# A change to a kernel

A Trainium2 kernel in raw Bass. Each change is traced through the code before it is run; then its result is given, and at the end why.

## The inputs

From the reference program:

~~~python
D_MODEL = 1024
BATCH = 1
SEQ = 512
DEPTH = 2
CHUNK = 64
HEAD_DIM = 64
CONV_WIDTH = 4
ROPE_THETA = 10000.0
EPS = 1e-6
N_BRANCH = 4
LRU_WIDTH = D_MODEL
LRU_BLOCKS = D_MODEL // HEAD_DIM
LRU_BLOCK = LRU_WIDTH // LRU_BLOCKS
LRU_C = 8.0
SSD_WIDTH = D_MODEL
SSD_HEAD_DIM = 64
SSD_HEADS = SSD_WIDTH // SSD_HEAD_DIM
SSD_GROUPS = 2
SSD_STATE = 128
SSD_CONV_CH = SSD_WIDTH + 2 * SSD_GROUPS * SSD_STATE
SWA_HEADS = D_MODEL // HEAD_DIM
SWA_KV_HEADS = 4
SWA_WIDTH = SWA_HEADS * HEAD_DIM
SWA_KV_WIDTH = SWA_KV_HEADS * HEAD_DIM
WINDOW = 128
WINDOW_CHUNKS = WINDOW // CHUNK
DIFF_HEADS = D_MODEL // (2 * HEAD_DIM)
DIFF_WIDTH = DIFF_HEADS * 2 * HEAD_DIM
Q_BLOCK = 128
IN_SIZES = (LRU_WIDTH, LRU_WIDTH,
            SSD_WIDTH, SSD_CONV_CH, SSD_HEADS,
            SWA_WIDTH, SWA_KV_WIDTH, SWA_KV_WIDTH, SWA_WIDTH,
            DIFF_WIDTH, DIFF_WIDTH, DIFF_WIDTH, DIFF_WIDTH,
            N_BRANCH * D_MODEL)
D_IN = sum(IN_SIZES)
~~~

The reference program's inputs, by name, type and shape:

~~~text
x: float32 [1, 512, 1024]
pre_norm_g: float32 [2, 1024]
w_in: float32 [2, 1024, 15376]
b_merge: float32 [2, 4096]
lru_conv_w: float32 [2, 4, 1024]
lru_conv_b: float32 [2, 1024]
lru_w_r: float32 [2, 16, 64, 64]
lru_b_r: float32 [2, 1024]
lru_w_i: float32 [2, 16, 64, 64]
lru_b_i: float32 [2, 1024]
lru_lambda: float32 [2, 1024]
ssd_conv_w: float32 [2, 4, 1536]
ssd_conv_b: float32 [2, 1536]
ssd_dt_bias: float32 [2, 16]
ssd_a_log: float32 [2, 16]
ssd_d: float32 [2, 16]
ssd_norm_g: float32 [2, 1024]
swa_sinks: float32 [2, 16]
diff_lq1: float32 [2, 64]
diff_lk1: float32 [2, 64]
diff_lq2: float32 [2, 64]
diff_lk2: float32 [2, 64]
diff_norm_g: float32 [2, 128]
w_branch: float32 [2, 4, 1024, 1024]
w_out: float32 [2, 1024, 1024]
post_norm_g: float32 [2, 1024]
~~~

## The kernel

This version passes the check below. Parts that the changes do not touch are left out, as marked.

~~~python
import math
from contextlib import ExitStack
import numpy as np
import concourse.bass as bass
from concourse import mybir
F32 = mybir.dt.float32
F16 = mybir.dt.float16
BF16 = mybir.dt.bfloat16
ACT = mybir.ActivationFunctionType
ALU = mybir.AluOpType
AX = mybir.AxisListType.X
P = 128
D = 1024
S = 512
L = 2
KT = D // P
ST = S // P
HD = 64
# ... lines 19 to 31 left out
PANELS = []
# ... lines 33 to 54 left out
SLOT = {(k, i): p for p, (k, i, _, _) in enumerate(PANELS)}
# ... lines 56 to 62 left out
SSD_SLOT = [16, 17, 18, 19, 21, 22, 23, 24]
SSD_END = {20: 0, 25: 1}
TURN_OF = {SLOT[("conv", _i)] + (2 if _i == 8 else 1): _i for _i in (8, 0, 2, 4, 6)}
SWA0 = SLOT[("qc", 0)] + 3
DIFF0 = SLOT[("qd", 0)] + 5
DIFF_END = {DIFF0 + 4 * h + 4: h for h in range(4)}
CONV_SLOTS = [p for p in range(NP) if PANELS[p][0] in ("xa", "conv")]
GATES_AT = 2
SCAN_SLOT = {(SLOT[("vc", 0)] if _j == 3 else SLOT[("ga", _j)] + 2): _j for _j in range(4)}
# ... lines 72 to 89 stand in the diff
}
ENTERED_BY_PARTS = {"xn_T", "h_hi", "h_lo"}
def at(name, n, layer):
    return (layer - (name in ENTERED_BY_PARTS)) * PER_LAYER[name] + n
# ... lines 94 to 120 left out
def gate_uses(tile):
    return sum(PANELS[t // 2][0] in ("ga", "z", "gc", "gd") for t in range(tile + 1))
def conv_tiles(p):
# ... lines 124 to 130 stand in the diff
def program(nc, x, w_in, w_branch, w_out, w_r, w_i, cols_a, cols_b, rows, post_g, consts, out):
    ctx = ExitStack()
    with ctx:
        def sb(name, shape, dt=F32):
            return ctx.enter_context(nc.sbuf_tensor(name, shape, dt))
        xres = sb("xres", [P, ST, D])
        hT = sb("hT", [P, 2, KT, S], F16)
        M = sb("M", [P, 8, S])
        ys = sb("ys", [P, 2, 4096])
        X = sb("X", [P, 11264])
        Y = sb("Y", [P, 8416])
        stage = sb("stage", [P, NS, KT, PW])
        wsp = sb("wsp", [P, NB, 2, KT, PW], F16)
        G = sb("G", [P, 2, S])
        T = sb("T", [P, 1024])
        K = sb("K", [P, K_KEPT])
        rowp = sb("rowp", [P, R_N])
# ... lines 148 to 161 stand in the diff
        Y_HI = [half(0, 0), half(1, 0)]
        Y_LO = [half(0, 1), half(1, 1)]
        cbuf, rbuf, wbuf, abuf = (M[:, 2 * i:2 * i + 2, :] for i in range(4))
        lru_mem = ys[:, 1, :].rearrange("p (t s) -> p t s", s=S)
        vbuf, gbuf, hbuf = (lru_mem[:, 2 * i:2 * i + 2, :] for i in range(3))
        BT = X[:, 0:1024].rearrange("p (g s) -> p g s", g=2)
        CT = X[:, 1024:2048].rearrange("p (g s) -> p g s", g=2)
        Bseq = X[:, 2048:3072].rearrange("p (c n) -> p c n", c=ST)
# ... lines 170 to 186 left out
        kC, kloC = stacked(Y[:, 0:1024]), stacked(Y[:, 1024:2048])
        vC = Y[:, 2048:3072].rearrange("p (c n) -> p c n", c=ST)
        vE = Y[:, 7168:8192].rearrange("p (c n) -> p c n", c=ST)
        qC = [Y[:, 3072 + 1024 * b:4096 + 1024 * b].bitcast(F16).rearrange("p (u c t n) -> p t u c n", u=2, c=8, t=2) for b in range(2)]
        qC_chunks = [Y[:, 3072 + 1024 * b:4096 + 1024 * b].bitcast(F16).rearrange("p (u c n) -> p u c n", u=2, c=8) for b in range(2)]
        gC = [Y[:, 5120 + 1024 * b:6144 + 1024 * b].rearrange("p (u s) -> p u s", u=2) for b in range(2)]
# ... lines 193 to 199 stand in the diff
        dtv, dta, cs, ecs, dend, cdec = (Y[:, 7296 + 64 * i:7360 + 64 * i].rearrange("p (c j) -> p c j", c=ST) for i in range(6))
# ... lines 201 to 207 stand in the diff
        dO = Y[:, 4096:5120].rearrange("p (n e) -> p n e", n=8)
        dy = Y[:, 5120:6144].rearrange("p (u s) -> p u s", u=2)
        dsq = Y[:, 8192:8320].bitcast(BF16).rearrange("p (e n) -> p e n", e=2)
        pg = Y[:, 0:1024]
        Mseq = M[:, :, :].rearrange("p a b -> p (a b)").rearrange("p (s n) -> p s n", s=ST)
        rowsA, rowsB = X[0:A_N, 8192:8192 + P], X[0:B_N, 8192 + P:8192 + 2 * P]
        wo = X[:, 0:8192].bitcast(F16).rearrange("p (h k n) -> p h k n", h=2, k=KT)
# ... lines 215 to 235 left out
        names = ["cols_in", "first_in", "step_in", "second_in", "rows_in", "first_turned", "first_cols", "first_hi",
                 "first_lo", "first_par", "xn_ready", "stored", "wbd_zero", "wbd_in", "post_in", "load0", "load1",
                 "hi_done", "lo_done", "tile_done", "act_free", "dve_free", "gate_ready", "act_chain", "dve_chain",
                 "pool_chain", "xn_T", "h_hi", "h_lo", "dt_raw", "sp_in", "sp_exp", "dta_ready", "cs_done",
                 "cs_ready", "dec_ready", "lru_par", "conv_first", "lru_gates", "lru_a", "lru_v", "lru_w", "lru_a2",
                 "lru_vv", "lru_ww", "lru_beta", "lru_bw", "lru_y", "y_hi", "y_lo", "conv_tanh", "conv_silu",
                 "xt_done", "xt_read", "rope_dma", "rope_sin", "rope_done", "rope_hi", "rope_lo", "rope_stack",
                 "ssd_tri", "ssd_x", "ssd_g", "ssd_exp", "ssd_mt", "ssd_y", "ssd_read", "ssd_out", "ssd_st",
# ... lines 244 to 252 stand in the diff
            if p < OUT0:
                return wsp[:, p % NB, h]
            return wo[:, h, :, PW * (p - OUT0):PW * (p - OUT0) + PW]
# ... lines 256 to 322 left out
        def turned_lo(dve, layer, last):
            for k in range(KT):
                dve.wait_ge(s["h_hi"], at("h_hi", KT * last + k + 1, layer))
                tokens = late if last else early
                dve.scalar_tensor_tensor(out=hT[:, 1, k, tokens], in0=turned_at(k, last), scalar=colA[:, A_G + k:A_G + k + 1],
                                         in1=hT[:, 0, k, tokens], op0=ALU.mult, op1=ALU.subtract).then_inc(s["h_lo"], 1)
# ... lines 329 to 331 left out
        def _(sp):
# ... lines 333 to 340 left out
            sp.dma_start(Y[:, 0:K_N - K_KEPT], consts[:, K_KEPT:K_N]).then_inc(s["masks_in"], 16)
            sp.dma_start(K[:, K_COS:K_KEPT], consts[:, K_COS:K_KEPT]).then_inc(s["tables_in"], 16)
            def one_layer(layer, nxt):
# ... lines 344 to 349 left out
                sp.wait_ge(s["wbd_zero"], at("wbd_zero", 1, layer))
                for r, w in enumerate((w_r, w_i)):
                    for o in range(2):
# ... lines 353 to 360 stand in the diff
                        sp.wait_ge(s["rope_lo"], at("rope_lo", 2 * rope_index(p - 4) + 2, layer))
                        for t, (own, other) in enumerate(((slice(0, HD), slice(HD, P)), (slice(HD, P), slice(0, HD)))):
                            if kind == "kc":
# ... lines 364 to 383 left out
                else:
# ... lines 385 to 388 left out
                    sp.wait_ge(s["stored"], 32 * ST)
# ... lines 390 to 392 left out
        def _(pe):
            pe.wait_ge(s["consts_in"], 16)
            start_tensor(pe, 0)
            def one_layer(layer, nxt):
                def mm(o, a, b, start, stop):
                    return pe.matmul(o, a, b, start=start, stop=stop, skip_group_check=True)
                def wait_bank(tile):
                    if tile < 4 and layer > 0:
                        pe.wait_ge(s["dve_free"], at("dve_free", dve_frees(2 * NP - 4 + tile), layer - 1))
                    if tile >= 4:
                        if freed_by_vector(tile - 4):
                            pe.wait_ge(s["dve_free"], at("dve_free", dve_frees(tile - 4), layer))
# ... lines 405 to 431 left out
                def tile_product(p, u):
# ... lines 433 to 439 left out
                    if p - 1 in DIFF_END:
                        pe.wait_ge(s["df_y"], at("df_y", 2 * DIFF_END[p - 1] + u + 1, layer))
# ... lines 442 to 473 left out
                def before(p):
                    if p in SSD_SLOT:
# ... lines 476 to 480 left out
                        if q > 0:
                            pe.wait_ge(s["ssd_read"], at("ssd_read", q, layer))
                            pe.wait_ge(s["ssd_st"], at("ssd_st", q - (q > 3), layer))
                        if q == 4:
# ... lines 485 to 497 stand in the diff
                            pe.wait_ge(s["sw_n"], at("sw_n", n + 1, layer))
                            if n >= 2:
                                pe.wait_ge(s["sw_y"], at("sw_y", n - 1, layer))
# ... lines 501 to 529 left out
                    if DIFF0 <= p < DIFF0 + 16:
                        for e in range(2):
# ... lines 532 to 537 left out
                            if n >= 2:
                                pe.wait_ge(s["df_or"], at("df_or", n - 1, layer))
# ... lines 540 to 545 left out
                            last.then_inc(s["df_s"], 1)
                def between(p):
                    if p == 0:
# ... lines 549 to 555 left out
                        last.then_inc(s["dt_raw"], 1)
                    if p == SUMS_IN:
                        pe.wait_ge(s["lru_v"], at("lru_v", 2, layer))
                        pe.wait_ge(s["lru_w"], at("lru_w", 2, layer))
# ... lines 560 to 566 stand in the diff
                        pe.wait_ge(s["ssd_mt"], at("ssd_mt", q + 1, layer))
                        pe.wait_ge(s["ssd_x"], at("ssd_x", q + 1, layer))
                        for j in range(8):
                            mm(PS[:, 4, HD * j:HD * j + HD], est[:, j, :], xdt[:, j, :], True, True)
                        if c > 0:
                            pe.wait_ge(s["ssd_st"], at("ssd_st", 3 * g + c, layer))
                            last = mm(PS[:, 6, :], CT[:, g, c * P:c * P + P], state.rearrange("p j n -> p (j n)"), True, True)
                        if c < 3:
                            last = mm(PS[:, 5, :], Bseq[:, c, g * P:g * P + P], xw.rearrange("p j n -> p (j n)"), True, True)
                        last.then_inc(s["ssd_out"], 1)
# ... lines 577 to 597 left out
                def gates(p):
                    if p > 0 and PANELS[p - 1][0] == "ga":
                        for u in range(2):
                            t = 2 * PANELS[p - 1][1] + u
                            if t == 0:
                                pe.wait_ge(s["wbd_in"], at("wbd_in", 64, layer))
                                pe.wait_ge(s["dt_raw"], at("dt_raw", 1, layer))
# ... lines 605 to 610 stand in the diff
                            pe.wait_ge(s["dve_free"], at("dve_free", dve_frees(2 * SLOT[("xa", t // 2)] + u), layer))
                            mm(PS[:, 4 + 2 * u, :], wbd[:, t, 0, :], cbuf[:, u, :], True, True)
                            mm(PS[:, 5 + 2 * u, :], wbd[:, t, 1, :], cbuf[:, u, :], True, True).then_inc(s["lru_gates"], 1)
                def middle(p):
                    if p in TURN_OF:
                        i = TURN_OF[p]
                        for u in range(2):
                            n = [8, 0, 2, 4, 6].index(i) * 2 + u
                            pe.wait_ge(s["conv_silu"], at("conv_silu", conv_tiles(SLOT[("conv", i)]) - 8 + 1 + u, layer))
# ... lines 620 to 623 left out
                            if p in SSD_SLOT and u == 0:
                                pe.wait_ge(s["ssd_st"], at("ssd_st", SSD_SLOT.index(p) + 1, layer))
# ... lines 626 to 629 left out
                    if p in SSD_END:
                        g = SSD_END[p]
                        pe.wait_ge(s["ssd_norm"], at("ssd_norm", g + 1, layer))
# ... lines 633 to 743 left out
        def _(act):
# ... lines 745 to 766 left out
            def one_layer(layer, nxt):
                def link(ins):
                    chain[0] += 1
                    ins.then_inc(s["act_chain"], 1)
                    act.wait_ge(s["act_chain"], chain[0])
# ... lines 772 to 780 left out
                def evacuate(p, u):
# ... lines 782 to 785 left out
                    if kind in ("ga", "z", "gc", "gd", "mg"):
                        n = gate_writes(tile)
                        if n >= 2:
                            act.wait_ge(s["dve_free"], at("dve_free", dve_frees(gate_user(n - 2)), layer))
# ... lines 790 to 821 left out
                    elif kind == "out":
                        square = 3072 + S * (2 * i + u)
                        act.activation(Y[:, square:square + S], bank, ACT.Square, accum_out=part[:, i, u:u + 1]).then_inc(s["out_sq"], 1)
                def square(g, c):
                    act.wait_ge(s["ssd_y"], at("ssd_y", 4 * g + c + 1, layer))
                    link(act.activation(squares, z[g][:, c, :], ACT.Square, accum_out=gss[:, c:c + 1]))
# ... lines 828 to 838 stand in the diff
                def exponentials(p):
                    if DIFF0 <= p < DIFF0 + 16:
                        for e in range(2):
# ... lines 842 to 844 left out
                            act.activation(dE[:, e, 0, 0:nk], PS[:, 4 + 2 * e, 0:nk], ACT.Exp, bias=dm[:, e, 0:1], accum_out=dsum[:, e, 0:1])
# ... lines 846 to 856 left out
                def before(p):
                    if p in SCAN_SLOT:
                        for u in range(2):
                            t = 2 * SCAN_SLOT[p] + u
                            act.wait_ge(s["lru_y"], at("lru_y", t + 1, layer))
                            copy(Y_HI[0][:, t, :], hbuf[:, u, :]).then_inc(s["y_hi"], 1)
                    if p > 0 and PANELS[p - 1][0] == "ga":
                        j = PANELS[p - 1][1]
                        act.wait_ge(s["lru_par"], at("lru_par", 1, layer))
                        for u in range(2):
                            t = 2 * j + u
                            act.wait_ge(s["lru_gates"], at("lru_gates", t + 1, layer))
# ... lines 869 to 877 left out
                    if p > 0 and PANELS[p - 1][0] == "conv":
                        for u in range(2):
                            n = conv_tiles(p - 1) + u
                            act.wait_ge(s["dve_free"], at("dve_free", dve_frees(2 * (p - 1) + u), layer))
# ... lines 882 to 884 left out
                    if SWA0 <= p < SWA0 + 8:
                        for e in range(2):
# ... lines 887 to 891 left out
                            act.activation(sd[:, e], sd[:, e], ACT.Exp).then_inc(s["sw_e"], 1)
                    if p in DIFF_END:
                        mean = dss[:, DIFF_END[p] % 2]
                        act.wait_ge(s["df_or"], at("df_or", 8 * DIFF_END[p] + 8, layer))
                        act.activation(mean, mean, ACT.Sqrt, scale=1.0 / P, bias=eps).then_inc(s["df_sq"], 1)
                def between(p):
# ... lines 898 to 901 left out
                    if p == 0:
                        act.wait_ge(s["sp_in"], at("sp_in", 1, layer))
                        link(act.activation(ea, rowp[:, R_AL:R_AL + 16], ACT.Exp))
                        act.activation(spw[:, 2, :], spw[:, 1, :], ACT.Exp).then_inc(s["sp_exp"], 1)
# ... lines 906 to 908 left out
                    if p == MIXES_IN:
                        act.wait_ge(s["lam_e"], at("lam_e", 1, layer))
                        act.activation(lsum, lsum, ACT.Exp).then_inc(s["lam_e"], 1)
                    if p == SUMS_IN:
                        act.wait_ge(s["cs_done"], at("cs_done", 1, layer))
                        act.wait_ge(s["cs_ready"], at("cs_ready", 1, layer))
# ... lines 915 to 926 left out
                def middle(p):
                    if p - 1 in DIFF_END:
                        h2 = DIFF_END[p - 1]
                        for u in range(2):
                            act.wait_ge(s["df_y"], at("df_y", 2 * h2 + u + 1, layer))
                            if h2 == 0 and u == 0:
                                act.wait_ge(s["tile_done"], at("tile_done", 2 * (SLOT[("br", 7)] + 1), layer))
# ... lines 934 to 956 left out
                    if DIFF0 <= p < DIFF0 + 16:
                        for e in range(2):
# ... lines 959 to 961 left out
                            if n >= 2:
                                act.wait_ge(s["df_or"], at("df_or", n - 1, layer))
                            act.activation(dsq[:, e], PS[:, 5 + 2 * e, 0:P], ACT.Square, accum_out=dss[:, (n // 8) % 2, n % 8:n % 8 + 1])\
                                .then_inc(s["df_or"], 1)
                def rotated_hi(p):
# ... lines 967 to 970 left out
                    if kind in ("qd", "kd") and i >= 2:
                        act.wait_ge(s["df_s"], at("df_s", 8 * (i - 1), layer))
                    if kind == "qc" and i == 0:
                        act.wait_ge(s["ssd_out"], at("ssd_out", 8, layer))
                    act.wait_ge(s["rope_done"], at("rope_done", rope_index(p - 1) + 1, layer))
                    for t in range(2):
                        copy(dst[HD * t:HD * t + HD, t], by_chunks(kind, rcos[HD * t:HD * t + HD])).then_inc(s["rope_hi"], 1)
                def after(p):
                    if SWA0 < p <= SWA0 + 8:
                        for e in range(2):
# ... lines 981 to 983 left out
                            if n == 0:
                                act.wait_ge(s["tile_done"], at("tile_done", 2 * (SLOT[("br", 3)] + 1), layer))
                            copy(Y_HI[0][:, 2 * j:2 * j + 2, i * P:i * P + P], sy[:, e]).then_inc(s["y_hi"], 1)
                    if PANELS[p][0] == "br" and PANELS[p][1] >= 12:
                        i = PANELS[p][1] - 12
                        for u in range(2):
                            act.wait_ge(s["m_acc"], at("m_acc", 16 + 2 * i + u + 1, layer))
                            if i == 0 and u == 0:
                                act.wait_ge(s["tile_done"], at("tile_done", 2 * (SLOT[("br", 11)] + 1), layer))
                            copy(Y_HI[0][:, 2 * i + u, :], M[:, 2 * i + u, :], 1.0 / P).then_inc(s["m_hi"], 1)
                for p in range(NP):
# ... lines 995 to 1007 left out
                    if p >= OUT0:
# ... lines 1009 to 1011 left out
                        if nxt:
                            act.wait_ge(s["x_new"], at("x_new", q + 1, layer))
                            link(act.activation(ys[:, 1, D * q:D * q + D], xres[:, q, :], ACT.Square, accum_out=nss[:, q:q + 1]))
                            act.activation(nss[:, q:q + 1], nss[:, q:q + 1], ACT.Sqrt, scale=1.0 / D, bias=eps).then_inc(s["pre_ss"], 1)
# ... lines 1016 to 1025 left out
        def _(dve):
# ... lines 1027 to 1038 left out
            for k in range(KT):
                dve.wait_ge(s["whole_hi"], k + 1)
                dve.scalar_tensor_tensor(out=hT[:, 1, k, :], in0=whole_at(k), scalar=colA[:, A_G + k:A_G + k + 1],
                                         in1=hT[:, 0, k, :], op0=ALU.mult, op1=ALU.subtract).then_inc(s["whole_lo"], 1)
            dve.wait_ge(s["first_hi"], at("first_hi", 2, 0))
            low_half(dve, dtws, dtw).then_inc(s["first_lo"], 1)
# ... lines 1045 to 1053 stand in the diff
                    chain[0] += 1
                    ins.then_inc(s["dve_chain"], 1)
                    dve.wait_ge(s["dve_chain"], chain[0])
                def stt(o, a, c, b, op0, op1):
                    return dve.scalar_tensor_tensor(out=o, in0=a, scalar=c, in1=b, op0=op0, op1=op1)
                def tt(o, a, b, op):
                    return dve.tensor_tensor(o, a, b, op)
                def split_lo(n):
                    p = LOADS[n]
                    dve.wait_ge(s["hi_done"], at("hi_done", n, layer))
                    stt(split_part(p, 1), stage[:, n % NS], WS, split_part(p, 0), ALU.mult, ALU.subtract).then_inc(s["lo_done"], 1)
                def convolve(u, bank, taps, col, step):
# ... lines 1066 to 1068 left out
                    stt(cbuf[:, u, 3:S], bank[:, 0:S - 3], taps[:, col:col + 1], cbuf[:, u, 3:S], ALU.mult, ALU.add).then_inc(s["dve_free"], 1)
                def evacuate(p, u):
# ... lines 1071 to 1073 left out
                    if kind in ("ga", "z", "gc", "gd"):
# ... lines 1075 to 1084 left out
                        stt(dst, g, 1.0, b, ALU.add, ALU.mult).then_inc(s["dve_free"], 1)
                    elif kind in ("xa", "conv"):
# ... lines 1087 to 1091 left out
                        dve.wait_ge(s["dve_free"], at("dve_free", dve_frees(tile), layer))
                    elif kind == "br":
# ... lines 1094 to 1102 left out
                        stt(dst, G[:, u], 1.0, bank, ALU.add, ALU.mult).then_inc(s["dve_free"], 1)
# ... lines 1104 to 1129 left out
                def scores_in(p):
# ... lines 1131 to 1142 left out
                    if DIFF0 <= p < DIFF0 + 16:
                        for e in range(2):
                            n = 2 * (p - DIFF0) + e
                            nk = (n % 4 + 1) * P
                            dve.wait_ge(s["df_s"], at("df_s", n + 1, layer))
# ... lines 1148 to 1203 left out
                def local_gated(p):
                    if SWA0 < p <= SWA0 + 8:
                        for e in range(2):
# ... lines 1207 to 1209 left out
                            if n % 4 == 0:
                                dve.wait_ge(s["dve_free"], at("dve_free", dve_frees(2 * SLOT[("gc", j)] + 1), layer))
# ... lines 1212 to 1215 left out
                def scans(p):
                    if p in SCAN_SLOT:
                        for u in range(2):
# ... lines 1219 to 1223 left out
                            stt(hbuf[:, u, :], hbuf[:, u, :], 1.0 / 256, gbuf[:, u, :], ALU.mult, ALU.mult).then_inc(s["lru_y"], 1)
                def between(p):
                    if p == 0:
                        dve.wait_ge(s["rows_in"], at("rows_in", 16, layer))
                        dve.wait_ge(s["dt_raw"], at("dt_raw", 1, layer))
# ... lines 1229 to 1234 left out
                        stt(dta, dtv, -1.0, ea.unsqueeze(1).to_broadcast([P, ST, 16]), ALU.mult, ALU.mult).then_inc(s["dta_ready"], 1)
# ... lines 1236 to 1238 left out
                    if p == MIXES_IN:
                        prod = spw[:, 8:10, :].rearrange("p i n -> p (i n)")[:, 0:128].rearrange("p (i n) -> p i n", i=2)
                        lq = rowp[:, R_LQ:R_LQ + 256].rearrange("p (i t n) -> p i t n", i=2, t=2)
                        dve.wait_ge(s["dta_ready"], at("dta_ready", 1, layer))
# ... lines 1243 to 1249 left out
                        for t in range(2):
                            own = slice(HD * t, HD * t + HD)
                            sinks = rowp[:, R_SINK:R_SINK + 16].rearrange("p (h t) -> p h t", t=2)
                            link(dve.tensor_copy(sinkP[own], sinks[own, :, t]))
                    if p == SUMS_IN:
                        dve.wait_ge(s["cs_done"], at("cs_done", 1, layer))
# ... lines 1256 to 1264 stand in the diff
                        yf = yt.rearrange("p j n -> p (j n)")
                        dve.wait_ge(s["ssd_out"], at("ssd_out", q + 1, layer))
                        if c == 0:
                            dve.tensor_copy(state.rearrange("p j n -> p (j n)"), PS[:, 5, :]).then_inc(s["ssd_st"], 1)
                        elif c < 3:
                            link(tt(state, state, cdec[:, c, 8 * g:8 * g + 8].unsqueeze(2).to_broadcast([P, 8, HD]), ALU.mult))
                            tt(state.rearrange("p j n -> p (j n)"), state.rearrange("p j n -> p (j n)"), PS[:, 5, :], ALU.add)\
                                .then_inc(s["ssd_st"], 1)
# ... lines 1273 to 1275 left out
                        tt(yf, yf, PS[:, 4, :], ALU.add).then_inc(s["ssd_read"], 1)
                        dve.wait_ge(s["ssd_read"], at("ssd_read", q + 1, layer))
                        if c > 0:
                            link(tt(yf, yf, inter[:, :, :].rearrange("p j n -> p (j n)"), ALU.add))
                        tt(z[g][:, c, :], z[g][:, c, :], yf, ALU.mult).then_inc(s["ssd_y"], 1)
                def middle(p):
# ... lines 1282 to 1288 left out
                    if p in DIFF_END:
                        h2 = DIFF_END[p]
                        for u in range(2):
# ... lines 1292 to 1294 left out
                            stt(dy[:, u, :], PS[:, (2 * p + 2 + u) % 4, :], ng2, gD[h2 % 2][:, u, :], ALU.mult, ALU.mult).then_inc(s["df_y"], 1)
                    if not (DIFF0 <= p < DIFF0 + 16 or SWA0 <= p < SWA0 + 8):
                        rotated(p)
                def rotated(p):
                    if p > 0 and PANELS[p - 1][0] in ROTATED:
                        n = rope_index(p - 1)
                        dve.wait_ge(s["rope_sin"], at("rope_sin", n + 1, layer))
                        tt(rcos, rcos, rswap, ALU.add).then_inc(s["rope_done"], 1)
                def head_norm(p):
                    if p in DIFF_END:
                        h2 = DIFF_END[p]
                        dve.wait_ge(s["df_sq"], at("df_sq", h2 + 1, layer))
                        link(dve.reciprocal(drs, dss[:, h2 % 2]))
                        tt(dO, dO, drs.unsqueeze(2).to_broadcast([P, 8, P]), ALU.mult).then_inc(s["df_n"], 1)
# ... lines 1309 to 1315 left out
                for p in range(NP):
# ... lines 1317 to 1336 left out
                    if p >= OUT0:
# ... lines 1338 to 1342 left out
                        def gained(u):
                            half_q = slice(S * u, S * u + S)
                            tt(Mseq[:, q, half_q], PS[:, (2 * p + u) % 4], pg[:, half_q], ALU.mult).then_inc(s["dve_free"], 1)
# ... lines 1346 to 1348 left out
                        tt(ss[:, q:q + 1], part[:, q, 0:1], part[:, q, 1:2], ALU.add).then_inc(s["fin_sum"], 1)
                        gained(1)
                        dve.wait_ge(s["dve_free"], at("dve_free", dve_frees(2 * p + 1), layer))
# ... lines 1352 to 1358 left out
                        if nxt:
                            stt(xres[:, q, :], Mseq[:, q, :], rin[:, q:q + 1], xres[:, q, :], ALU.mult, ALU.add).then_inc(s["x_new"], 1)
                            dve.wait_ge(s["pre_ss"], at("pre_ss", q + 1, layer))
# ... lines 1362 to 1373 left out
        def _(pool):
            def one_layer(layer, nxt):
                def tt(o, a, b, op):
                    return pool.tensor_tensor(o, a, b, op)
                def rope(p):
                    n = rope_index(p)
                    if n == 0:
# ... lines 1381 to 1397 stand in the diff
                    pool.wait_ge(s["rope_hi"], at("rope_hi", 2 * n + 2, layer))
                    if kind in ("qc", "qd"):
                        pool.wait_ge(s["rope_stack"], at("rope_stack", stacked_after(n - 1), layer))
                    hi = {"kc": kC, "qc": qC[i % 2], "qd": qD[i % 2], "kd": kD[i % 2]}[kind]
                    for t in range(2):
                        own = slice(HD * t, HD * t + HD)
                        dst = {"kc": kloC[own, t], "qc": rlo[own], "qd": rlo[own], "kd": kloD[i % 2][own, t]}[kind]
                        tt(by_chunks(kind, dst), by_chunks(kind, rcos[own]), hi[own, t], ALU.subtract).then_inc(s["rope_lo"], 1)
# ... lines 1406 to 1409 left out
                for p in range(NP):
                    if p > 0 and PANELS[p - 1][0] == "ga":
                        j = PANELS[p - 1][1]
                        pool.wait_ge(s["lru_beta"], at("lru_beta", j + 1, layer))
                        for u in range(2):
                            t = 2 * j + u
                            pool.wait_ge(s["lru_ww"], at("lru_ww", t + 1, layer))
                            tt(wbuf[:, u, :], wbuf[:, u, :], vbuf[:, u, :], ALU.mult).then_inc(s["lru_bw"], 1)
                    if p in SSD_SLOT:
                        q = SSD_SLOT.index(p)
                        g, c = divmod(q, 4)
                        if q > 0:
                            pool.wait_ge(s["ssd_out"], at("ssd_out", q, layer))
                            pool.wait_ge(s["ssd_y"], at("ssd_y", q, layer))
                        if c == 0:
                            pool.wait_ge(s["xt_read"], at("xt_read", 6 + 4 * g, layer))
                            pool.wait_ge(s["dec_ready"], at("dec_ready", 1, layer))
                            pool.wait_ge(s["dta_ready"], at("dta_ready", 1, layer))
                        xv = xs[g][:, c, :].rearrange("p (j n) -> p j n", j=8)
                        def head(v):
                            return v.unsqueeze(2).to_broadcast([P, 8, HD])
                        hs = slice(8 * g, 8 * g + 8)
                        tt(xdt, xv, head(dtv[:, c, hs]), ALU.mult).then_inc(s["pool_chain"], 1)
                        tt(yt, xv, head(rowp[:, R_D + 8 * g:R_D + 8 * g + 8]), ALU.mult)
# ... lines 1434 to 1442 stand in the diff
                    if p in SCAN_SLOT:
                        for u in range(2):
                            t = 2 * SCAN_SLOT[p] + u
                            pool.wait_ge(s["y_hi"], at("y_hi", t + 1, layer))
                            tt(Y_LO[0][:, t, :], hbuf[:, u, :], Y_HI[0][:, t, :], ALU.subtract).then_inc(s["y_lo"], 1)
                    if p == SWA0 - 1:
                        pool.wait_ge(s["ssd_T"], at("ssd_T", 8, layer))
                        pool.wait_ge(s["act_free"], at("act_free", act_frees(2 * SLOT[("vc", 0)] + 1), layer))
                        pool.tensor_copy(vE[0:HD], vC[0:HD]).then_inc(s["sw_vE"], 1)
                        pool.wait_ge(s["sw_vE"], at("sw_vE", 1, layer))
                        pool.tensor_copy(vE[HD:P, 1:ST], vC[HD:P, 0:ST - 1]).then_inc(s["sw_vE"], 1)
                        pool.wait_ge(s["sw_vE"], at("sw_vE", 2, layer))
                        pool.tensor_copy(vE[HD:P, 0], vC[HD:P, 0]).then_inc(s["sw_vE"], 1)
                        pool.wait_ge(s["sw_vE"], at("sw_vE", 3, layer))
                    if SWA0 < p <= SWA0 + 8:
                        for e in range(2):
# ... lines 1459 to 1461 left out
                            tt(Y_LO[0][:, 2 * j:2 * j + 2, i * P:i * P + P], sy[:, e], Y_HI[0][:, 2 * j:2 * j + 2, i * P:i * P + P],
                               ALU.subtract).then_inc(s["y_lo"], 1)
                    if p - 1 in DIFF_END:
                        h2 = DIFF_END[p - 1]
                        for u in range(2):
                            pool.wait_ge(s["y_hi"], at("y_hi", 24 + 2 * h2 + u + 1, layer))
                            tt(Y_LO[1][:, 2 * h2 + u, :], dy[:, u, :], Y_HI[1][:, 2 * h2 + u, :], ALU.subtract).then_inc(s["y_lo"], 1)
                    if PANELS[p][0] == "br" and PANELS[p][1] >= 4:
                        i = PANELS[p][1]
                        for u in range(2):
                            pool.wait_ge(s["dve_free"], at("dve_free", dve_frees(2 * p + u), layer))
                            t = 2 * (i % 4) + u
                            tt(M[:, t, :], M[:, t, :], T[:, S * u:S * u + S], ALU.add).then_inc(s["m_acc"], 1)
# ... lines 1475 to 1479 left out
def by_chunks(kind, v):
    return v.rearrange("p u (c n) -> p u c n", n=HD) if kind == "qc" else v
def rope_index(p):
    return sum(PANELS[q][0] in ROTATED for q in range(p))
def shape_constants():
    k = np.zeros((P, K_N), np.float32)
# ... lines 1486 to 1492 stand in the diff
    k[:, K_COS:K_COS + S] = np.cos(ang)
    k[:, K_SIN:K_SIN + S] = np.sin(ang) * np.where(i % HD < 32, -1, 1)[:, None]
    for b in (0, HD):
        k[b, K_ML:K_ML + HD] = 1
        k[b + 1, K_ML + HD:K_ML + P] = 1
        k[b, K_MR:K_MR + HD] = NEG
        k[b, K_MR + 192:K_MR + 256] = NEG
# ... lines 1500 to 1525 left out
~~~

## The check

Each version is built for the chip and then run in the instruction-level simulator with its race detector on. The run must end, and the outputs must be finite and agree with the reference within bounds. A version can fail by a data race, a semaphore race, a deadlock, NaN or inf, wrong values, a read of memory that it has not written, or a refusal by the build. The simulator fills memory that was never written with NaN and refuses most reads of bytes that still belong to an earlier tile.

## Change 1, to the kernel above

~~~diff
--- before.py
+++ after.py
@@ -72,18 +72,21 @@
 LOCAL_OUT_AT = 8
 HEADS_AT = 14
 SUMS_IN = SLOT[("ga", 1)]
+ROWS_OUT_AT = SUMS_IN + 5
+ROWS_IN_AT = {SLOT[("vc", 0)] + 1: 0, SLOT[("vc", 0)] + 3: 1}
+ROWS_IN_AT.update({SSD_SLOT[_q] + 3: _q + 2 for _q in range(6)})
 MIXES_IN = SLOT[("ga", 2)]
 PER_LAYER = {
     "act_free": 68, "cols_in": 32, "conv_first": 20, "conv_silu": 12, "conv_tanh": 12, "cs_done": 1, "cs_ready": 1,
     "dec_ready": 1, "df_T": 32, "df_Tr": 32, "df_a": 32, "df_e": 32, "df_m": 32, "df_n": 4, "df_nT": 8, "df_o": 32,
-    "df_or": 32, "df_s": 32, "df_sq": 4, "df_y": 8, "dt_raw": 1, "dta16_ready": 1, "dta_ready": 1, "dve_free": 92,
+    "df_or": 32, "df_s": 32, "df_sq": 4, "df_y": 8, "dt_raw": 1, "cs_rows": 1, "rows_out": 16, "seg_in0": 64, "seg_in1": 64, "dta_ready": 1, "dve_free": 92,
     "fin_ss": 4, "fin_sum": 4, "first_cols": 2, "first_hi": 2, "first_in": 16, "first_lo": 2, "first_par": 3,
     "first_turned": 1, "gate_ready": 32, "h_hi": 16, "h_lo": 16, "hi_done": 79, "lam_e": 2, "lo_done": 79,
     "load0": 624, "lru_a2": 8, "lru_beta": 4, "lru_bw": 8, "lru_gates": 8, "lru_par": 1, "lru_v": 8, "lru_vv": 8,
     "lru_w": 8, "lru_ww": 8, "lru_y": 8, "m_acc": 24, "m_hi": 8, "m_lo": 8, "out_sq": 8, "pool_chain": 8,
     "post_in": 16, "pre_ss": 4, "rope_dma": 832, "rope_done": 13, "rope_hi": 26, "rope_lo": 26, "rope_sin": 13,
     "rope_stack": 576, "rows_in": 16, "second_in": 16, "sp_exp": 1, "sp_in": 1, "ssd_T": 8, "ssd_exp": 8, "ssd_g": 8,
-    "ssd_mt": 8, "ssd_norm": 2, "ssd_out": 8, "ssd_read": 8, "ssd_ss": 2, "ssd_st": 6, "ssd_tri": 16, "ssd_x": 8,
+    "ssd_mt": 8, "ssd_norm": 2, "ssd_out": 8, "ssd_read": 8, "ssd_ss": 2, "ssd_st": 6, "ssd_tri": 8, "ssd_diff": 8, "ssd_x": 8,
     "ssd_y": 8, "step_in": 16, "sw_T": 16, "sw_Ta": 16, "sw_e": 16, "sw_m": 16, "sw_n": 16, "sw_o": 16, "sw_s": 16,
     "sw_vE": 3, "sw_y": 16, "tile_done": 160, "wbd_in": 64, "wbd_zero": 1, "x_new": 4, "xn_T": 16, "xn_ready": 4,
     "xt_done": 10, "xt_read": 10, "y_hi": 32, "y_lo": 32, "yb_hi": 8, "yb_lo": 8,
@@ -124,7 +127,7 @@
     return 2 * sum(q < p for q in CONV_SLOTS)
 K_ID, K_TRI, K_ONES, K_COS, K_SIN = 0, 128, 256, 384, 896
 K_KEPT = 1408
-K_STRICT, K_ML, K_MR, K_N = 1408, 1536, 1664, 1920
+K_ML, K_MR, K_N = 1408, 1536, 1792
 A_G, A_BM, A_CW, A_CB, A_BR, A_BI, A_LAM, A_N = 0, 8, 40, 72, 80, 88, 96, 104
 B_CW, B_CB, B_NG, B_DG, B_N = 0, 48, 60, 68, 69
 R_DTB, R_AL, R_D, R_SINK, R_LQ, R_LI, R_N = 0, 16, 32, 48, 64, 320, 322
@@ -148,14 +151,13 @@
         colA = sb("colA", [P, A_N])
         halfA = sb("halfA", [P, A_N])
         masks = sb("masks", [P, 3 * P], BF16)
-        tris = sb("tris", [P, 2 * P], F16)
         colB = sb("colB", [P, B_N])
         small = sb("small", [P, 141])
         taps = sb("taps", [P, 80])
+        sums = nc.dram_tensor("sums", (L, HD, P), F32, kind="Internal").ap()
         PS = ctx.enter_context(nc.psum_tensor("PS", [P, 8, 512], F32))
         ident, tri, ones = (K[:, a:a + P] for a in (K_ID, K_TRI, K_ONES))
         maskQ, maskK = masks[:, 0:P], masks[:, P:3 * P]
-        strict16, tri16 = tris[:, 0:P], tris[:, P:2 * P]
         cosT, sinT = K[:, K_COS:K_COS + S], K[:, K_SIN:K_SIN + S]
         def half(b, part):
             return ys[:, b, 2048 * part:2048 * part + 2048].bitcast(F16).rearrange("p (t s) -> p t s", s=S)
@@ -193,7 +195,7 @@
         wbd = Y[:, 3072:5120].rearrange("p (t r n) -> p t r n", t=8, r=2)
         dtw = Y[:, 2048:2176].rearrange("p (k n) -> p k n", k=KT)
         dtws = Y[:, 2176:2304].bitcast(F16).rearrange("p (h k n) -> p h k n", h=2, k=KT)
-        dtri = Y[:, 3072:4096].bitcast(F16).rearrange("p (h j l) -> p h j l", h=2, j=8)
+        seg = [Y[:, 3072:4096].rearrange("p (j l) -> p j l", j=8), M[:, 6:8, :].rearrange("p u (j l) -> p (u j) l", j=4)]
         est = Y[:, 4096:5120].rearrange("p (j l) -> p j l", j=8)
         xdt, xw, state, yt = (Y[:, 5120 + 512 * i:5632 + 512 * i].rearrange("p (j n) -> p j n", j=8) for i in range(4))
         gm = Y[:, 7168:7296]
@@ -201,7 +203,7 @@
         spw = Y[:, 7680:8400].rearrange("p (i n) -> p i n", n=72)
         ea = Y[:, 8400:8416]
         inter = Y[:, 7680:8192].rearrange("p (j n) -> p j n", j=8)
-        dta16 = cs.rearrange("p c j -> p (c j)").bitcast(F16).rearrange("p (h c j) -> p h c j", h=2, c=ST)
+        csT = Y[0:HD, 7680:7808]
         dE = Y[:, 0:2048].rearrange("p (e t n) -> p e t n", e=2, t=2)
         dA = Y[:, 2048:3072].rearrange("p (e n) -> p e n", e=2)
         dPT = Y[:, 3072:4096].rearrange("p (e n) -> p e n", e=2)
@@ -244,9 +246,10 @@
                  "ssd_ss", "ssd_norm", "ssd_T", "yb_hi", "yb_lo", "sw_vE", "sw_s", "sw_m", "sw_e", "sw_n", "sw_T",
                  "sw_Ta", "sw_o", "sw_y", "lam_e", "df_s", "df_m", "df_e", "df_a", "df_T", "df_Tr", "df_o", "df_or",
                  "df_sq", "df_n", "df_nT", "df_y", "m_acc", "m_hi", "m_lo", "out_sq", "fin_sum", "fin_ss", "x_new",
-                 "pre_ss", "dta16_ready"]
+                 "pre_ss", "cs_rows", "rows_out", "seg_in0", "seg_in1", "ssd_diff"]
         s = {n: ctx.enter_context(nc.semaphore(n)) for n in kept + names}
         load = [s["load0"], s["load1"]]
+        seg_in = [s["seg_in0"], s["seg_in1"]]
         x_in = [s["x_in0"], s["x_in1"], s["x_in2"], s["x_in3"]]
         early, late = slice(0, 3 * P), slice(3 * P, S)
         def split_part(p, h):
@@ -353,8 +356,24 @@
                         sp.dma_start(wbd[HD * o:HD * o + HD, :, r, HD * o:HD * o + HD],
                                      w[layer:layer + 1].rearrange("a (t o) i j -> o i (a t) j", o=2)[o])\
                             .then_inc(s["wbd_in"], 16)
+                def load_rows_of_sums(q):
+                    g, c = divmod(q, 4)
+                    if q == 0:
+                        sp.wait_ge(s["rows_out"], at("rows_out", 16, layer))
+                        sp.wait_ge(s["lru_gates"], at("lru_gates", 8, layer))
+                    if q == 1:
+                        sp.wait_ge(s["lru_y"], at("lru_y", 8, layer))
+                    if q >= 2:
+                        sp.wait_ge(s["ssd_exp"], at("ssd_exp", q - 1, layer))
+                    row = 16 * c + 8 * g
+                    sp.dma_start(seg[q % 2], sums[layer:layer + 1, row:row + 8, :].to_broadcast([P, 8, P])).then_inc(seg_in[q % 2], 16)
                 for p in range(2, NP):
                     load_panel(p)
+                    if p == ROWS_OUT_AT:
+                        sp.wait_ge(s["cs_rows"], at("cs_rows", 1, layer))
+                        sp.dma_start(sums[layer], csT).then_inc(s["rows_out"], 16)
+                    if p in ROWS_IN_AT:
+                        load_rows_of_sums(ROWS_IN_AT[p])
                     if p >= 4 and PANELS[p - 4][0] in ROTATED:
                         kind, i = PANELS[p - 4][0:2]
                         sp.wait_ge(s["rope_hi"], at("rope_hi", 2 * rope_index(p - 4) + 2, layer))
@@ -485,13 +504,7 @@
                             pe.wait_ge(s["yb_hi"], at("yb_hi", 4, layer))
                             pe.wait_ge(s["yb_lo"], at("yb_lo", 4, layer))
                         pe.wait_ge(s["xt_read"], at("xt_read", transposed_before(p), layer))
-                        mm(PS[:, 4, 0:P], BT[:, g, c * P:c * P + P], CT[:, g, c * P:c * P + P], True, True)
-                        pe.wait_ge(s["ssd_tri"], at("ssd_tri", 2 * q + 2, layer))
-                        for h in range(2):
-                            for part16 in range(2):
-                                last = mm(PS[:, 5 + h, :], strict16, dtri[:, part16, 4 * h:4 * h + 4, :].rearrange("p j l -> p (j l)"),
-                                          part16 == 0, part16 == 1)
-                        last.then_inc(s["ssd_g"], 1)
+                        mm(PS[:, 4, 0:P], BT[:, g, c * P:c * P + P], CT[:, g, c * P:c * P + P], True, True).then_inc(s["ssd_g"], 1)
                     if SWA0 < p <= SWA0 + 8:
                         for e in range(2):
                             n = 2 * (p - 1 - SWA0) + e
@@ -560,7 +573,8 @@
                         pe.wait_ge(s["dta_ready"], at("dta_ready", 1, layer))
                         d = dta.rearrange("p c j -> p (c j)")
                         mm(PS[:, 5, 0:64], tri, d, True, True)
-                        mm(PS[:, 6, 0:64], ones, d, True, True).then_inc(s["cs_done"], 1)
+                        mm(PS[:, 6, 0:64], ones, d, True, True)
+                        mm(PS[0:HD, 7, 0:P], d, tri, True, True).then_inc(s["cs_done"], 1)
                     if p in SSD_SLOT:
                         q = SSD_SLOT.index(p)
                         g, c = divmod(q, 4)
@@ -605,6 +619,7 @@
                                 pe.wait_ge(s["dta_ready"], at("dta_ready", 1, layer))
                             if t == 2:
                                 pe.wait_ge(s["dec_ready"], at("dec_ready", 1, layer))
+                                pe.wait_ge(s["cs_rows"], at("cs_rows", 1, layer))
                             if t >= 2:
                                 pe.wait_ge(s["lru_w"], at("lru_w", t - 1, layer))
                                 pe.wait_ge(s["lru_v"], at("lru_v", t - 1, layer))
@@ -828,11 +843,10 @@
                 def decays(p):
                     if p in SSD_SLOT:
                         q = SSD_SLOT.index(p)
-                        act.wait_ge(s["ssd_g"], at("ssd_g", q + 1, layer))
+                        act.wait_ge(s["ssd_tri"], at("ssd_tri", q + 1, layer))
                         if q > 0:
                             act.wait_ge(s["ssd_out"], at("ssd_out", q, layer))
-                        act.activation(est.rearrange("p j l -> p (j l)"), PS[:, 5:7, :].rearrange("p b n -> p (b n)"), ACT.Exp)\
-                            .then_inc(s["ssd_exp"], 1)
+                        act.activation(est, seg[q % 2], ACT.Exp).then_inc(s["ssd_exp"], 1)
                     if p in SSD_END:
                         square(SSD_END[p], ST - 1)
                         act.activation(gss, gss, ACT.Sqrt, scale=1.0 / (512 * P * P), bias=eps).then_inc(s["ssd_ss"], 1)
@@ -1045,9 +1059,7 @@
             second_vector(dve, 0)
             dve.wait_ge(s["masks_in"], 16)
             dve.wait_ge(s["consts_in"], 16)
-            dve.tensor_copy(strict16, Y[:, 0:P])
-            dve.tensor_copy(masks[:, :], Y[:, P:4 * P])
-            dve.tensor_copy(tri16, tri).then_inc(s["tables_cast"], 1)
+            dve.tensor_copy(masks[:, :], Y[:, 0:3 * P]).then_inc(s["tables_cast"], 1)
             chain = [0]
             def one_layer(layer, nxt):
                 def link(ins):
@@ -1256,9 +1268,7 @@
                         link(dve.tensor_copy(cs.rearrange("p c j -> p (c j)"), PS[:, 5, 0:64]))
                         tt(dend.rearrange("p c j -> p (c j)"), PS[:, 6, 0:64], cs.rearrange("p c j -> p (c j)"), ALU.subtract)\
                             .then_inc(s["cs_ready"], 1)
-                        dve.wait_ge(s["cs_ready"], at("cs_ready", 1, layer))
-                        link(dve.tensor_copy(dta16[:, 0], dta))
-                        tt(dta16[:, 1], dta, dta16[:, 0], ALU.subtract).then_inc(s["dta16_ready"], 1)
+                        dve.tensor_copy(csT, PS[0:HD, 7, 0:P]).then_inc(s["cs_rows"], 1)
                     if p in SSD_SLOT:
                         q = SSD_SLOT.index(p)
                         g, c = divmod(q, 4)
@@ -1381,17 +1391,15 @@
                         pool.wait_ge(s["tables_in"], 16)
                     pool.wait_ge(s["rope_dma"], at("rope_dma", 64 * (n + 1), layer))
                     tt(rswap, rswap, sinT.unsqueeze(1).to_broadcast([P, 2, S]), ALU.mult).then_inc(s["rope_sin"], 1)
-                def triangle(q):
+                def segments(q):
                     g, c = divmod(q, 4)
+                    here = cs[:, c, 8 * g:8 * g + 8].unsqueeze(2).to_broadcast([P, 8, P])
                     if q == 0:
-                        pool.wait_ge(s["dta16_ready"], at("dta16_ready", 1, layer))
-                        pool.wait_ge(s["lru_gates"], at("lru_gates", 8, layer))
-                    else:
-                        pool.wait_ge(s["ssd_g"], at("ssd_g", q, layer))
-                    for part16 in range(2):
-                        tt(dtri[:, part16], tri16.unsqueeze(1).to_broadcast([P, 8, P]),
-                           dta16[:, part16, c, 8 * g:8 * g + 8].unsqueeze(2).to_broadcast([P, 8, P]), ALU.mult)\
-                            .then_inc(s["ssd_tri"], 1)
+                        pool.wait_ge(s["cs_ready"], at("cs_ready", 1, layer))
+                    pool.wait_ge(seg_in[q % 2], at("seg_in0", 16 * (q // 2 + 1), layer))
+                    tt(seg[q % 2], seg[q % 2], here, ALU.subtract).then_inc(s["ssd_diff"], 1)
+                    pool.wait_ge(s["ssd_diff"], at("ssd_diff", q + 1, layer))
+                    tt(seg[q % 2], seg[q % 2], tri.unsqueeze(1).to_broadcast([P, 8, P]), ALU.mult).then_inc(s["ssd_tri"], 1)
                 def rotated_lo(p):
                     kind, i = PANELS[p][0:2]
                     n = rope_index(p)
@@ -1434,9 +1442,9 @@
                         pool.wait_ge(s["pool_chain"], at("pool_chain", q + 1, layer))
                         tt(xw, xdt, head(dend[:, c, hs]), ALU.mult).then_inc(s["ssd_x"], 1)
                         if q < 7:
-                            triangle(q + 1)
+                            segments(q + 1)
                     if p + 1 == SSD_SLOT[0]:
-                        triangle(0)
+                        segments(0)
                     if p > 0 and PANELS[p - 1][0] in ROTATED:
                         rope(p - 1)
                         rotated_lo(p - 1)
@@ -1486,7 +1494,6 @@
     i = np.arange(P)
     k[:, K_ID:K_ID + P] = np.eye(P)
     k[:, K_TRI:K_TRI + P] = i[:, None] <= i[None, :]
-    k[:, K_STRICT:K_STRICT + P] = i[:, None] > i[None, :]
     k[:, K_ONES:K_ONES + P] = 1
     inv = (1.0 / (np.float32(10000.0) ** (np.arange(0, HD, 2, dtype=np.float32) / HD))).astype(np.float32)
     ang = (np.arange(S, dtype=np.float32)[None, :] * inv[i % 32][:, None]).astype(np.float32)
~~~

### Trace

1. The hunks, in order.
 - Constants: `ROWS_OUT_AT`, `ROWS_IN_AT`; `PER_LAYER` gains `cs_rows` 1, `rows_out` 16, `seg_in0/1` 64, `ssd_diff` 8; `ssd_tri` goes from 16 to 8; `dta16_ready` goes.
 - `K_STRICT` goes; `K_ML`, `K_MR`, `K_N` become 1408, 1536, 1792.
 - `tris` goes; DRAM `sums` (2, 64, 128) comes.
 - `dtri` becomes `seg`: `Y[:, 3072:4096]` and `M[:, 6:8]`.
 - `dta16` (over `cs`) becomes `csT = Y[0:64, 7680:7808]`.
 - Semaphore names change: one out, five in.
 - SP: one DMA out, eight broadcast DMAs back per layer.
 - PE: strict matmuls and the `ssd_tri` wait go; a third sums matmul enters bank 7; gates wait for `cs_rows`.
 - ACT: `est` comes from `seg` in SBUF.
 - DVE: mask casts shift; `csT` copy replaces the `dta16` split.
 - Pool: `triangle` becomes `segments`.
 - `shape_constants` drops the strict table.

2. Arithmetic. Before, `strict16.T @ (tri*dta)` gave the sum of dta over m < k <= l, which is cs[l] - cs[m] for m <= l and 0 elsewhere. Now `mm(PS[0:HD, 7, 0:P], d, tri)` is d.T @ tri: [64,128], row 16c+j, column l, the running sum. `row = 16 * c + 8 * g` picks the eight heads; q=5 gives g=1, c=1, row 24; q=7 gives row 56, ending at 64. Partition m of `seg` then holds cs[l], `here` subtracts cs[m], and the multiply by `tri` (m <= l) zeroes the rest. For m > l a finite number times 0 gives 0, as before, so the exponential sees no overflow there. Values agree.

3. Constants. The DMA fills `Y[:, 0:384]` from columns 1408:1792, and `masks` copies `Y[:, 0:3 * P]`, ML then MR. 128 + 256 = 384. This closes.

4. Bank 7 at `SUMS_IN`. Could a gate result still be there? PE first waits for `lru_v` 2 and `lru_w` 2, the consumers of tiles 0 and 1; tile 1 used banks 6 and 7. Also `dta_ready` is waited for. The next writer is the gate for t=3, after t=2's wait for `cs_rows`, which the copy of bank 7 increments. The increment `cs_done` moved to the third matmul, and the Trainium skill's TensorE page says matmuls complete in program order, so banks 5 and 6 are covered. Transposes in this stretch using bank 7 would already have no guard in the fully printed `gates`, which has no `xt_read` wait. Closed as far as printed.

5. `csT` bytes. They overlap `spw` rows 0 and 1 (7680:7824) and `inter`. Row 1 is read by ACT at p=0, `sp_exp` follows, and the softplus ends before `dta_ready`, which precedes `cs_done`. The `MIXES_IN` use, rows 8 and 9, starts at 8256. `inter` is first used at q=1, after `seg_in` came from DMAs that waited for `rows_out`. The middle softplus lines are left out. `csT` has a writer, DVE, before the DMA waits for `cs_rows`. `cs` itself is no longer overwritten by `dta16`, so `here` reads true sums; Pool waits for `cs_ready`, and the next printed overwrite is `vE` after `ssd_T` 8.

6. Semaphore counts. Even q gives 0, 2, 4, 6: four times 16 = 64 on `seg_in0`; odd q the same on `seg_in1`. The wait `at("seg_in0", 16 * (q // 2 + 1))` serves both since both have 64 per layer. At layer 1, q=3: 64+32 = 96 on `seg_in1`. Can two DMAs share a semaphore in flight? q+2 is issued only after `ssd_exp` of q, which follows `seg_in` of q. No. `rows_out` is one DMA per layer. `ssd_diff` and `ssd_tri` reach 8.

7. Slot reuse of `seg[0]` and `est`. `seg[0]` and `est` lie on `wbd`. SP waits for `lru_gates` 8 before q=0, so PE has finished with `wbd`; ACT's `est` write follows via `ssd_tri` 1. For q >= 2, `ssd_exp` q-1 means exponentials 0 to q-2 are complete: q=2 waits for 1, q=7 for 6. `est` is protected from PE by `ssd_out` q. Later `qC` waits for `ssd_out` 8.

8. `seg[1]` is `abuf`, also accumulator tiles 6 and 7. `lru_y` 8 covers the last scan. Could the `br` 3 evacuation write M[6:8] while odd q is live? The panel list is left out, but counts bound it: xa 4, ga 4, conv 6, z 4, vc 1 make 19, all needed before the second SSD group's gating near slot 21; with four mg and four br panels that makes 27, so `br` 3 cannot be before slot 26. The last odd q is slot 24. DVE reaches `br` 3 after its wait for `ssd_out` 8. This closes, given gate panels precede their products.

9. Removed waits. PE loses `ssd_tri`; it only guarded `dtri`. The SSD products now write banks 5 and 6 only in `between`, after `ssd_mt`, `ssd_x`, and the `before` waits `ssd_read` and `ssd_st`. ACT loses `ssd_g`, since it no longer reads PSUM there. Did DVE's reading of bank 4 into `gm` lean on `ssd_exp` for order with PE? That line is left out; `ssd_g` still follows the G matmul, and the print cannot settle which wait `gm` uses. PE rewrites bank 4 after `ssd_mt`.

10. Deadlock through SP, which also loads panels. At iteration p it waits for work in slot p-3: q=2 at 19 for the exponential of slot 16, q=6 at 24 for slot 21, q=7 at 25 for slot 22. The existing rope waits at p have the same lag: panel p-4 is rotated in slot p-3. q=1 at `vc`+3 waits for scans at slot `vc`. q=0 waits for gates in `ga` 3 + 1; the special key for `_j == 3` suggests `vc` lies off `ga` 3 + 2, but the distance is left out. The other way, Pool needs q=2 in slot 17, q=5 in slot 21 (SP 22), q=7 in slot 23 (SP 25). SP reaches 25 after stages of earlier panels are split, work that precedes Pool's slot 23. The row load stands before the rope block in its iteration. `ROWS_OUT_AT` lags five. No cycle shows. A key collision would need `vc` at slot 16 or later, whereas slot 15 already needs q=0.

11. Legality. `seg[1]` merges u (step 512) and j (step 128, count 4) into eight steps of 128. The source has partition step 0, which the DMA page permits for sources; rows are 512 bytes, 64 per engine. Pool's operands are all SBUF. `csT` is a PSUM to SBUF copy by DVE. Pool's in-place multiply waits for `ssd_diff`, though the GPSIMD page asks only across cores. `tri` is ordered through `cs_ready`. Space shrinks.

12. Weighing. No certain fault was found. Riskiest is `seg[1]` on the accumulators; `lru_y` 8 closes its start and the panel count its end. What remains are unprinted `gm` waits and the panel order. The forecast is a pass.

Verdict before the run: it passes the check (chance of passing: 80 in 100).

### Result

The version passed the check. It also gave the right result on a Trainium2 chip.

## Why change 1 passed

A near version failed with a data race:

~~~text
PsumBankConflict: PSUM bank conflict (core 0): PE WRITE(PS) and the earlier DVE READ(PS) both use PSUM bank 7, partitions 0-31, and nothing orders them: the earlier instruction is DVE instruction #76 and engine PE is only synchronized with DVE instructions through #75.
Prior Instruction I-15953 : DVE TensorCopy out=[dt.float32@Y_set+7680:[[8416, 64], [1, 128]]] in=[dt.float32@PS_set+3584:[[4096, 64], [1, 128]]]  update:S[cs_rows]++1
[cut]
~~~

From that version to this one:

~~~diff
--- before.py
+++ after.py
@@ -620,4 +620,5 @@
                             if t == 2:
                                 pe.wait_ge(s["dec_ready"], at("dec_ready", 1, layer))
+                                pe.wait_ge(s["cs_rows"], at("cs_rows", 1, layer))
                             if t >= 2:
                                 pe.wait_ge(s["lru_w"], at("lru_w", t - 1, layer))
~~~

The new third sums matmul, `mm(PS[0:HD, 7, 0:P], d, tri, True, True)`, puts a DVE read on bank 7: `dve.tensor_copy(csT, PS[0:HD, 7, 0:P]).then_inc(s["cs_rows"], 1)`. That read comes after the copy and subtraction that read banks 5 and 6. The gate products then reuse the banks: at t=2 they write 4 and 5, at t=3 they write 6 and 7, through `mm(PS[:, 5 + 2 * u, :], wbd[:, t, 1, :], ...)` with u=1. At t=2 PE waits for `dec_ready` and, in this version, for `cs_rows`, which the bank 7 read itself increments.

The near version lacks only `pe.wait_ge(s["cs_rows"], at("cs_rows", 1, layer))`. Its message names DVE #76, the copy that updates `cs_rows`, and says PE was synchronized only through #75, likely the `dend` subtraction reached through `cs_ready` and `dec_ready`. The printed part of the message gives the PE write only as `PS`, bank 7, partitions 0-31; likely it is the t=3 gate product.

The rule, stated in the message and on the PSUM page, is that two engines may not touch one bank in one quadrant unordered. The page adds that the chip does not arbitrate such an overlap.

The trace in hindsight. The forecast was right. Step 4 decided it: it named t=3 as the next writer of bank 7 and `cs_rows`, incremented by the copy of that bank, as the guard; the near run shows the race without it. Steps 5, 8, 9 and 10 rested partly on left-out lines: the softplus middle, the panel order, the wait before `gm` is formed, and the distance from `ga` 3 to `vc`. The simulator pass settles these for the simulator: no race on `spw`, the accumulators or bank 4, and no deadlock through SP. The chip run gave the right result, which bears on the values in step 2.

To carry over. When a change adds a PSUM read in a bank that later matmuls reuse, check that the next writer waits on a semaphore raised by that read or by a later instruction ordered after it; a wait reached through an earlier instruction of the same engine does not cover it.
